# A change to a kernel

A Trainium2 kernel in Tile for eight cores. Each change is traced through the code before it is run; then its result is given, and at the end why.

## The inputs

From the reference program:

~~~python
D_MODEL = 1024
BATCH = 1
SEQ = 1024
DEPTH = 1
N_HEADS = 8
HEAD_DIM = 64
ATTN_WIDTH = N_HEADS * HEAD_DIM
IDX_HEADS = 8
IDX_DIM = 64
TOPK_MAX = 256
Q_BLOCK = 64
POOL_WIDTH = D_MODEL - ATTN_WIDTH
POOL_WINDOWS = (2, 4, 8, 16)
N_POOL_GROUPS = len(POOL_WINDOWS)
POOL_GROUP_DIM = POOL_WIDTH // N_POOL_GROUPS
D_FF = -(-8 * D_MODEL // (3 * 256)) * 256
ROPE_THETA = 10000.0
LN_EPS = 1e-5
ALPHA = (2.0 * DEPTH) ** 0.25
BETA = (8.0 * DEPTH) ** -0.25
N_MOD = 6
IN_SPLITS = (ATTN_WIDTH, ATTN_WIDTH, ATTN_WIDTH, POOL_WIDTH,
             IDX_HEADS * IDX_DIM, IDX_DIM, IDX_HEADS)
W_IN_COLS = sum(IN_SPLITS)
kernel_name = "hymba_dsa_pool_deepnorm_adaln"
_drawn_inputs = setup_float32
def setup_float32(seed: int = 0) -> dict:
    key = jax.random.key(0)
    ks = jax.random.split(key, 16)
    f32 = jnp.float32
    x = jax.random.normal(ks[0], (BATCH, SEQ, D_MODEL), f32)
    c = jax.random.normal(ks[1], (BATCH, D_MODEL), f32)
    w_mod = jax.random.normal(ks[2], (DEPTH, D_MODEL, N_MOD * D_MODEL), f32) * (0.5 * D_MODEL ** -0.5)
    b_mod = 0.02 * jax.random.normal(ks[3], (DEPTH, N_MOD * D_MODEL), f32)
    col_scale = np.concatenate([
        np.full(ATTN_WIDTH, 1.0), np.full(ATTN_WIDTH, 1.0),
        np.full(ATTN_WIDTH, BETA), np.full(POOL_WIDTH, BETA),
        np.full(IDX_HEADS * IDX_DIM, 1.0), np.full(IDX_DIM, 1.0), np.full(IDX_HEADS, 1.0)
    ]).astype(np.float32) * (D_MODEL ** -0.5)
    w_in = jax.random.normal(ks[4], (DEPTH, D_MODEL, W_IN_COLS), f32) * jnp.asarray(col_scale)
    w_pool = jax.random.normal(ks[5], (DEPTH, N_POOL_GROUPS, POOL_GROUP_DIM, POOL_GROUP_DIM), f32) * (POOL_GROUP_DIM ** -0.5)
    pool_scale = 1.0 + 0.1 * jax.random.normal(ks[6], (DEPTH, POOL_WIDTH), f32)
    w_o = jax.random.normal(ks[7], (DEPTH, D_MODEL, D_MODEL), f32) * (BETA * D_MODEL ** -0.5)
    ln1_g = 1.0 + 0.02 * jax.random.normal(ks[8], (DEPTH, D_MODEL), f32)
    ln1_b = 0.02 * jax.random.normal(ks[9], (DEPTH, D_MODEL), f32)
    w_gate = jax.random.normal(ks[10], (DEPTH, D_MODEL, D_FF), f32) * (D_MODEL ** -0.5)
    w_up = jax.random.normal(ks[11], (DEPTH, D_MODEL, D_FF), f32) * (BETA * D_MODEL ** -0.5)
    w_down = jax.random.normal(ks[12], (DEPTH, D_FF, D_MODEL), f32) * (BETA * D_FF ** -0.5)
    ln2_g = 1.0 + 0.02 * jax.random.normal(ks[13], (DEPTH, D_MODEL), f32)
    ln2_b = 0.02 * jax.random.normal(ks[14], (DEPTH, D_MODEL), f32)
    return {"x": x, "c": c, "w_mod": w_mod, "b_mod": b_mod, "w_in": w_in,
            "w_pool": w_pool, "pool_scale": pool_scale, "w_o": w_o,
            "ln1_g": ln1_g, "ln1_b": ln1_b, "w_gate": w_gate, "w_up": w_up,
            "w_down": w_down, "ln2_g": ln2_g, "ln2_b": ln2_b}
def setup_float32(seed=0):
    import zlib
    import numpy as np
    out = dict(_drawn_inputs(seed))
    spreads = {}
    factors = {'b_mod': 8.0,
     'pool_scale': 8.0,
     'ln1_g': 8.841,
     'ln1_b': 8.357,
     'ln2_g': 7.54,
     'ln2_b': 7.87}
    for name, (base, spread) in spreads.items():
        noise = np.random.default_rng([zlib.crc32(name.encode()), seed]).standard_normal(out[name].shape)
        drawn = base * np.exp(spread * noise) if base else spread * noise
        out[name] = __import__('jax').numpy.asarray(drawn.astype(out[name].dtype))
    for name, factor in factors.items():
        out[name] = (out[name] * factor).astype(out[name].dtype)
    return out
def setup_inputs():
    return {k: jnp.asarray(v).astype(jnp.bfloat16) for k, v in setup_float32(0).items()}
~~~

## The kernel

This version passes the check below. Parts that the changes do not touch are left out, as marked.

~~~python
import numpy as np
import ml_dtypes
import concourse.bass as bass
from concourse import mybir
from concourse.libnrt import PhysicalAddress, get_dma_mask_from_physical, logical_to_physical_core_id
from concourse.kernels.custom_comms.operand import DstId, remote_transfer
from statistics import NormalDist
from contextlib import ExitStack
BF = mybir.dt.bfloat16
F32 = mybir.dt.float32
I16 = mybir.dt.int16
I32 = mybir.dt.int32
A = mybir.AluOpType
AF = mybir.ActivationFunctionType
AX = mybir.AxisListType
ET = mybir.EngineType
RG = [list(range(8))]
ALPHA = 2.0 ** 0.25
EPS = 1e-5
WINS = (2, 4, 8, 16)
BW = 8192
NIT = 10
def input_shard_spec():
    return {}
def _tables():
# ... lines 26 to 32 left out
    for r in range(8):
# ... lines 34 to 43 left out
        pool[r, :, 0, :] *= np.tile((tok[:, None] // 128 == tok[None, :] // 128), (1, 4))
# ... lines 45 to 55 left out
    rot = np.zeros((128, 128), np.float32)
# ... lines 57 to 62 left out
    ident = np.zeros((128, 2, 128), np.float32)
    ident[:, 0] = np.eye(128)
    ident[:, 1] = rot
    i8 = np.tile(np.arange(1, 9, dtype=np.float32)[None, None], (8, 128, 1))
    return (pool.astype(bf), cap.astype(bf), csT.astype(bf), ident.astype(bf),
            np.concatenate([row, i8], 2).astype(np.float32))
def kernel(tc, ins, outs):
# ... lines 70 to 81 left out
    mm = nc.tensor.matmul
    V, S, G = nc.vector, nc.scalar, nc.gpsimd
    st = ExitStack()
    with st:
        P = st.enter_context(tc.sbuf_pool(name="P", bufs=1))
        ps = st.enter_context(tc.psum_pool(name="ps", bufs=1))
        st.enter_context(tc.manual_schedule(engines={ET.PE, ET.Activation, ET.DVE, ET.Pool, ET.SP}))
        def bank(shape=(128, 512), dt=F32):
            return ps.tile(list(shape), dt, name="mm", tag="mm", bufs=5)
        def w8(name, shape):
            return P.tile(list(shape), BF, name=name, tag="W8", bufs=9)
        def t_(name, shape, dt=BF, **kw):
            return P.tile(list(shape), dt, name=name, **kw)
        cT = t_("cT", [128, 8])
        la(out=cT[:], in_=ins["c"][0].rearrange("(k p) -> p k", p=128))
        ident = t_("ident", [128, 2, 128])
# ... lines 98 to 102 left out
        def wm_tile(n):
            return P.tile([128, 8, 256], BF, name=n, tag="wm", bufs=2)
        brow = t_("brow", [1, 3, 256])
        hb = pid % 2
        goff = pid * 256 + 2048 + (pid // 4) * 2048
        def ld_mod(t, i, off):
            for k in range(0, 8, 2):
                ld(out=t[:, k:k + 2, :], in_=wmod_d[:, k:k + 2, bass.ds(off, 256)])
            ld(out=brow[:, i, :], in_=ins["b_mod"][0:1, bass.ds(off, 256)])
        def ld_win(t, c0, n=512):
            for k in range(8):
                ld(out=t[:, k, :], in_=win_d[:, k, c0:c0 + n])
        wmA = wm_tile("wmA")
        ld_mod(wmA, 0, pid * 256)
        x_own = t_("x_own", [128, 1024])
        xj = x_d.rearrange("(j q) d -> j q d", q=128)
        for k in range(2):
            ld(out=x_own[:, 512 * k:512 * k + 512], in_=xj[:, bass.ds(pid * 16, 16), 512 * k:512 * k + 512])
        cs = t_("cs", [128, 2, 128])
        for k in range(2, 8):
            ld(out=w_ia[:, k, :], in_=win_d[:, k, 2048:2632])
        ld(out=cs[:], in_=T_cs[bass.ds(pid, 1), :, :, :].rearrange("o p a b -> (o p) a b"))
        w_k, w_v, w_q, w_u = [w8(n, (128, 8, 512)) for n in ("w_k", "w_v", "w_q", "w_u")]
        ld_win(w_k, 512)
        rowt = t_("rowt", [128, 13], F32)
        ld(out=rowt[:], in_=T_row[bass.ds(pid, 1), :, :].rearrange("o p a -> (o p) a"))
        cap = t_("cap", [128, 1024], tag="e6", bufs=1)
        ld_win(w_v, 1024)
        for k in range(2):
            ld(out=cap[:, 512 * k:512 * k + 512], in_=T_cap[bass.ds(pid, 1), :, 512 * k:512 * k + 512].rearrange("o p a -> (o p) a"))
        wmG = wm_tile("wmG")
        ld_mod(wmG, 1, goff)
        ld_win(w_q, 0)
        wo = t_("wo", [128, 8, 1024])
        wo_d = ins["w_o"][0].rearrange("(k p) n -> p k n", p=128)
        def ld_wo(ks):
            for k in ks:
                for s in range(2):
                    ld(out=wo[:, k, 512 * s:512 * s + 512], in_=wo_d[:, k, 512 * s:512 * s + 512])
        x_prev = t_("x_prev", [128, 1024], tag="e2", bufs=1)
        xo = x_d[112:1008, :].rearrange("(j q) d -> j q d", q=128)
        ptab = t_("ptab", [128, 2, 512], tag="e3", bufs=1)
        for k in range(2):
            c = slice(512 * k, 512 * k + 512)
            ld(out=x_prev[0:16, c], in_=x_d[bass.ds(((pid + 7) % 8) * 16, 16), c])
            ld(out=x_prev[16:128, c], in_=xo[:, bass.ds(pid * 16, 16), c])
            ld(out=ptab[:, k, :], in_=T_pool[bass.ds(pid, 1), :, k, :].rearrange("o p b -> (o p) b"))
        wpool = t_("wpool", [128, 4, 128])
        psc = t_("psc", [128, 4])
        gTb = t_("gTb", [128, 2, 8])
        gb = t_("gb", [128, 4, 1024])
# ... lines 154 to 160 left out
        wmB = wm_tile("wmB")
        ld_mod(wmB, 2, pid * 256 + 3072)
        kA = w8("kA", (128, 8, 4, 128))
        hp = w8("hp", (128, 8, 512))
# ... lines 165 to 167 left out
        NT = (4, 4, 3)
        wg, wu, wd = [], [], []
        def ld_ffn():
            for i, n in enumerate(NT):
                wg.append(w8(f"wg{i}", (128, 8, 128 * n)))
                wu.append(w8(f"wu{i}", (128, 8, 128 * n)))
                for t, d in ((wg[i], wgd), (wu[i], wud)):
                    for k in range(8):
                        ld(out=t[:, k, :], in_=d[:, k, bass.ds(hb * 1408 + 512 * i, 128 * n)])
                if i == 0:
                    for e, nm in enumerate(("ln1_g", "ln1_b")):
                        ld(out=gb[:, e, :], in_=ins[nm][0:1, :].broadcast_to([128, 1024]))
            for i, n in enumerate(NT):
                wd.append(w8(f"wd{i}", (128, n, 1024)))
                for m in range(n):
                    for s in range(2):
                        ld(out=wd[i][:, m, 512 * s:512 * s + 512], in_=wdd[:, bass.ds(hb * 11 + 4 * i + m, 1), 512 * s:512 * s + 512].rearrange("p o n -> p (o n)"))
            for i, n in enumerate(("ln2_g", "ln2_b")):
                ld(out=gb[:, 2 + i, :], in_=ins[n][0:1, :].broadcast_to([128, 1024]))
        def allgather(dst, src, pat, **sizes):
            with tc.collective(replica_groups=RG, shared_outs=[dst], sems=1) as cc:
                (rs,) = cc.sems
                n = cc.remote_dma_broadcast_einops(dst, src, remote_sem=rs, repeat=pat, sizes=sizes or None)
                cc.wait_inc(rs, n, acquire=[dst])
        half = t_("half", [128, 1], F32)
        G.memset(half[:], -0.5)
        zw = t_("zw", [128, 512], tag="rl", bufs=4)
        G.memset(zw[:], 0.0)
        hp5 = t_("hp5", [128, 1], F32)
        G.memset(hp5[:], 0.5)
        one1 = t_("one1", [1, 128])
        G.memset(one1[:], 1.0)
        ridx = t_("ridx", [128, 1024], F32)
# ... lines 201 to 206 left out
        pT = P.tile([128, 8, 8, 128], BF, name="pT", tag="big16")
        for j in range(1, 8):
            G.memset(pT[:, j, :, 0:16 * j], 0.0)
        vA = t_("vA", [128, 8, 8, 65])
        vn = t_("vn", [128, 8, 65])
# ... lines 212 to 214 left out
        S.activation(out=sc[:, 0, :], in_=cT[:], func=AF.Exp, scale=-1.0)
        V.tensor_scalar(out=sc[:, 1, :], in0=sc[:, 0, :], scalar1=1.0, scalar2=None, op0=A.add)
        V.reciprocal(out=sc[:, 2, :], in_=sc[:, 1, :])
        V.tensor_tensor(out=scb[:], in0=sc[:, 2, :], in1=cT[:], op=A.mult)
        scbb = t_("scbb", [128, 8, 128])
        def warm(n):
            pz = bank()
            for _ in range(n):
                mm(pz[:], lhsT=zw[:, 0:128], rhs=zw[:], start=True, stop=True)
        def mod_cols(w, i, dst, ev):
            pm = bank()
            for c in range(2):
                for k in range(8):
                    mm(pm[:, c:c + 1], lhsT=w[:, k, 128 * c:128 * c + 128], rhs=scb[:, k:k + 1], start=k == 0, stop=False)
                mm(pm[:, c:c + 1], lhsT=brow[:, i, 128 * c:128 * c + 128], rhs=one1[:, 0:1], start=False, stop=True)
            mine = t_(f"mine{i}", [128, 2], F32)
            ev(mine[:], pm[:, 0:2])
            allgather(dst[:], mine[:], "R p f -> S p R f")
        S.copy(scbb[:], scb[:].unsqueeze(2).broadcast_to([128, 8, 128]))
        warm(6)
        modT = t_("modT", [128, 8, 2], F32)
        mod_cols(wmA, 0, modT, V.tensor_copy)
        mT = modT[:].rearrange("p r c -> p (r c)")
        ptr = [ps.tile([128, 1024], BF, name="ptr", tag="tr"), bank((128, 1024), BF)]
        for a in range(2):
            for k in range(4):
                nc.tensor.transpose(ptr[a][:, 128 * k:128 * k + 128], x_own[:, 512 * a + 128 * k:512 * a + 128 * k + 128], ident[:, 0, :])
        warm(5)
        s1p = t_("s1p", [128, 8], F32)
        V.tensor_scalar(out=s1p[:], in0=mT[:, 8:16], scalar1=1.0, scalar2=None, op0=A.add)
        hT = t_("hT", [128, 8, 128], tag="e5", bufs=1)
        for k in range(4):
            V.tensor_scalar(out=hT[:, k, :], in0=ptr[0][:, 128 * k:128 * k + 128], scalar1=s1p[:, k:k + 1], scalar2=mT[:, k:k + 1], op0=A.mult, op1=A.add)
            S.activation(out=hT[:, 4 + k, :], in_=ptr[1][:, 128 * k:128 * k + 128], func=AF.Identity, scale=s1p[:, 4 + k:5 + k], bias=mT[:, 4 + k:5 + k])
        ikw = t_("ikw", [128, 8, 2, 64], tag="e0", bufs=1)
        for k in range(0, 8, 2):
            V.tensor_copy(ikw[:, k:k + 2, :, :], w_ia[:, k:k + 2, 512:576].unsqueeze(2).broadcast_to([128, 2, 2, 64]))
        def proj(wf, ntile, nm):
            pq = bank()
            for m in range(ntile):
                for k in range(8):
                    mm(pq[:, 128 * m:128 * m + 128], lhsT=wf(k, m), rhs=hT[:, k, :], start=k == 0, stop=k == 7)
            n = 128 * ntile
            raw = t_(nm + "_raw", [128, ntile, 128], tag="raw", bufs=2)
            S.copy(raw[:].rearrange("p m t -> p (m t)"), pq[:, :n])
            return raw
        def rot(raw, ntile):
            pr = bank()
            mm(pr[:, :128 * ntile], lhsT=ident[:, 1, :], rhs=raw[:].rearrange("p m t -> p (m t)"), start=True, stop=True)
            return pr[:, :128 * ntile].rearrange("p (m t) -> p m t", t=128)
        def combine(E, raw, pr, ntile, nm, dst):
            t1 = t_(nm + "_t1", [128, ntile, 128], tag="rt1", bufs=2)
            t2 = t_(nm + "_t2", [128, ntile, 128], tag="rt2", bufs=2)
            E.tensor_tensor(out=t1[:], in0=raw[:], in1=cs[:, 0:1, :].broadcast_to([128, ntile, 128]), op=A.mult)
            E.tensor_tensor(out=t2[:], in0=pr, in1=cs[:, 1:2, :].broadcast_to([128, ntile, 128]), op=A.mult)
            E.tensor_tensor(out=dst[:], in0=t1[:], in1=t2[:], op=A.add)
        def pool_rope(raw, nm, dst):
            pr = rot(raw, 4)
            prs = t_(nm + "_prs", [128, 4, 128], tag="prs", bufs=1)
            S.copy(prs[:], pr)
            combine(G, raw, prs[:], 4, nm, dst)
        ikT = t_("ikT", [128, 1, 128])
        ik_raw = proj(lambda k, m: ikw[:, k, :, :].rearrange("p a d -> p (a d)"), 1, "ik")
        pqi2 = [bank((128, 256)) for _ in range(2)]
        def iq_tiles(ms):
            for m in ms:
                for k in range(8):
                    mm(pqi2[m // 2][:, 128 * (m % 2):128 * (m % 2) + 128], lhsT=w_ia[:, k, 128 * m:128 * m + 128], rhs=hT[:, k, :], start=k == 0, stop=k == 7)
        iq_tiles((0,))
        ik_pr = rot(ik_raw, 1)
        combine(V, ik_raw, ik_pr, 1, "ik", ikT)
        ikA = t_("ikA", [128, 8, 128], tag="e7", bufs=1)
        allgather(ikA[:], ikT[:, 0, :], "R p f -> S p R f")
        iq_tiles((1,))
        iq_raw = t_("iq_raw", [128, 4, 128], tag="raw", bufs=2)
        iqv = iqZ[:].rearrange("p (m a) t -> p m a t", a=2)
        def iq_finish(c):
            m0 = 2 * c
            S.copy(iq_raw[:, m0:m0 + 2, :].rearrange("p m t -> p (m t)"), pqi2[c][:])
            pr = bank((128, 256))
            mm(pr[:], lhsT=ident[:, 1, :], rhs=iq_raw[:, m0:m0 + 2, :].rearrange("p m t -> p (m t)"), start=True, stop=True)
            t1 = t_(f"iqt1{c}", [128, 2, 128], tag="rt1", bufs=2)
            t2 = t_(f"iqt2{c}", [128, 2, 128], tag="rt2", bufs=2)
            V.tensor_tensor(out=t1[:], in0=iq_raw[:, m0:m0 + 2, :], in1=cs[:, 0:1, :].broadcast_to([128, 2, 128]), op=A.mult)
            V.tensor_tensor(out=t2[:], in0=pr[:].rearrange("p (m t) -> p m t", t=128), in1=cs[:, 1:2, :].broadcast_to([128, 2, 128]), op=A.mult)
            for a in range(2):
                p = slice(64 * a, 64 * a + 64)
                V.tensor_tensor(out=iqv[p, m0:m0 + 2, a, :], in0=t1[p, :, :], in1=t2[p, :, :], op=A.add)
            for a in range(2):
                p = slice(64 * a, 64 * a + 64)
                S.copy(iqB[p, m0:m0 + 2, 64 * a:64 * a + 64], iqv[p, m0:m0 + 2, a, 64:128])
        pw = bank()
        iw = t_("iw", [128, 8], F32)
        iwL = t_("iwL", [64, 8], F32)
        dg = t_("dg", [128, 8, 128], tag="e4", bufs=1)
        iq_finish(0)
        for k in range(8):
            mm(pw[:, 0:8], lhsT=hT[:, k, :], rhs=w_ia[:, k, 576:584], start=k == 0, stop=k == 7)
        for k in range(8):
            mm(pw[0:64, 8:16], lhsT=hT[:, k, 64:128], rhs=w_ia[:, k, 576:584], start=k == 0, stop=k == 7)
        iq_tiles((2, 3))
        V.tensor_scalar(out=iw[:], in0=pw[:, 0:8], scalar1=1.0 / (8.0 * 8.0 ** 0.5), scalar2=None, op0=A.mult)
        V.tensor_scalar(out=iwL[:], in0=pw[0:64, 8:16], scalar1=1.0 / (8.0 * 8.0 ** 0.5), scalar2=None, op0=A.mult)
        def diag(h):
            V.tensor_scalar(out=dg[:, h, :], in0=ident[:, 0, :], scalar1=iw[:, h:h + 1], scalar2=None, op0=A.mult)
        def diagB(m):
            V.tensor_scalar(out=dgB[0:64, m, 64:128], in0=ident[0:64, 0, 0:64], scalar1=iwL[:, 2 * m:2 * m + 1], scalar2=None, op0=A.mult)
            V.tensor_scalar(out=dgB[64:128, m, 64:128], in0=ident[64:128, 0, 64:128], scalar1=iw[64:128, 2 * m + 1:2 * m + 2], scalar2=None, op0=A.mult)
        for h in range(3):
            diag(h)
        kT = t_("kT", [128, 4, 128])
        k_raw = proj(lambda k, m: w_k[:, k, 128 * m:128 * m + 128], 4, "k")
        iq_finish(1)
        sc0 = ps.tile([128, 512], F32, name="sc0", tag="big", bufs=2)
        sc1 = ps.tile([128, 512], F32, name="sc1", tag="big", bufs=2)
        ikV = ikA[:].rearrange("p r (j i) -> p j r i", i=16)
        tk = t_("tk", [128, 64], F32)
        c1 = lambda i: tk[:, i:i + 1]
        bst = t_("bst", [128, 8], F32)
        rls = {}
        seq = [(0, h) for h in range(8)] + [(1, m) for m in range(4)]
        def qk(n):
            s, h = seq[n]
            pl = bank()
            mm(pl[:], lhsT=(iqB if s else iqZ)[:, h, :], rhs=ikV[:, 4 * s:4 * s + 4, :, :], start=True, stop=True)
            rl = t_("rl", [128, 512], tag="rl", bufs=4)
            if n % 2 == 0 or n == 9:
                S.activation(out=rl[:], in_=pl[:], func=AF.Relu)
            else:
                V.tensor_scalar(out=rl[:], in0=pl[:], scalar1=0.0, scalar2=None, op0=A.max)
            rls[n] = rl
        def acc(n):
            s, h = seq[n]
            mm((sc1 if s else sc0)[:], lhsT=(dgB if s else dg)[:, h, :], rhs=rls[n][:], start=h == 0, stop=h == (3 if s else 7))
        LAG = 3
        pv_ = bank()
        for n in range(12):
            qk(n)
            if n + 3 < 8:
                diag(n + 3)
            if 4 <= n < 8:
                diagB(n - 4)
            if n >= LAG:
                acc(n - LAG)
            if n == 3:
                k_pr = rot(k_raw, 4)
                combine(V, k_raw, k_pr, 4, "k", kT)
                allgather(kA[:], kT[:], "R p m t -> S p R m t")
            if n == 7:
                for k in range(8):
                    mm(pv_[:], lhsT=hT[:, k, :], rhs=w_v[:, k, :], start=k == 0, stop=k == 7)
                S.copy(vn[:, :, 0:64], pv_[:].rearrange("p (h d) -> p h d", h=8))
                allgather(vA[:].rearrange("p j h d -> p j (h d)"), vn[:].rearrange("p h d -> p (h d)"), "R (j i) c -> S (R i) j c", j=8, i=16)
            if n == 8 + LAG:
                V.tensor_reduce(out=tk[:, 0:1], in_=sc0[:], axis=AX.X, op=A.max, apply_absolute_value=True)
                V.bn_stats(out=bst[:, 0:6], in_=sc0[:])
                V.bn_aggr(out=tk[:, 2:4], in_=bst[:, 0:6])
        for n in range(12 - LAG, 12):
            acc(n)
        G.tensor_tensor(out=c1(9), in0=c1(3), in1=hp5[:], op=A.pow)
        pg = bank()
        for k in range(8):
            mm(pg[:, 0:256], lhsT=scbb[:, k, :], rhs=wmG[:, k, :], start=k == 0, stop=False)
        mm(pg[:, 0:256], lhsT=one1[:], rhs=brow[:, 1, :], start=False, stop=True)
        gm = t_("gm", [128, 256])
        S.mul(gm[:], pg[:, 0:256], 1.0 / ALPHA)
        gates = t_("gates", [128, 8, 256])
        allgather(gates[:], gm[:], "R p f -> S p R f")
        gv = gates[:].rearrange("p r c -> p (r c)")
        kAr = t_("kAr", [128, 4, 8, 128])
        kV = kA[:].rearrange("p r m (j i) -> p m j r i", i=16)
        for m in range(4):
            G.tensor_copy(kAr[:, m, :, :].rearrange("p j (r i) -> p j r i", i=16), kV[:, m, :, :, :])
        q_raw = proj(lambda k, m: w_q[:, k, 128 * m:128 * m + 128], 4, "q")
        qT = t_("qT", [128, 4, 128])
        pool_rope(q_raw, "q", qT)
        V.tensor_reduce(out=c1(1), in_=sc1[:], axis=AX.X, op=A.max, apply_absolute_value=True)
        V.tensor_scalar(out=c1(4), in0=c1(1), scalar1=c1(0), scalar2=1e-30, op0=A.max, op1=A.max)
        V.tensor_tensor(out=c1(5), in0=c1(4), in1=rowt[:, 4:5], op=A.mult)
        V.reciprocal(out=c1(6), in_=c1(5))
        u = t_("u", [128, 1024], I16)
        cand = t_("cand", [128, 12], F32)
# ... lines 397 to 399 left out
        for a, z in enumerate((sc0, sc1)):
            c = slice(512 * a, 512 * a + 512)
            V.scalar_tensor_tensor(out=u[:, c], in0=z[:], scalar=c1(6), in1=cap[:, c], op0=A.mult, op1=A.min)
        G.tensor_scalar(out=c1(10), in0=c1(9), scalar1=rowt[:, 0:1], scalar2=c1(2), op0=A.mult, op1=A.add)
        G.tensor_scalar(out=c1(11), in0=c1(10), scalar1=c1(6), scalar2=-32000.0 + BW / 2, op0=A.mult, op1=A.max)
        G.tensor_scalar(out=g16[:], in0=c1(11), scalar1=32000.0 - BW / 2, scalar2=None, op0=A.min)
        G.tensor_copy(cand[:, 0:1], g16[:])
        G.tensor_scalar(out=c1(12), in0=cand[:, 0:1], scalar1=-BW / 2, scalar2=rowt[:, 1:2], op0=A.add, op1=A.mult)
        G.tensor_scalar(out=c1(34), in0=c1(12), scalar1=rowt[:, 2:3], scalar2=-1024.0, op0=A.add, op1=A.mult)
        ww = t_("ww", [128, 1024], F32, tag="f4", bufs=2)
        S.activation(out=ww[:], in_=u[:], func=AF.Relu, scale=1024.0, bias=c1(34))
        G.tensor_tensor(out=ww[:], in0=ww[:], in1=ridx[:], op=A.add)
        junk = t_("junk", [128, 1024], tag="e1", bufs=1)
        for it in range(NIT):
            stp = BW / 4.0 / 2.0 ** it
            V.tensor_scalar(out=junk[:], in0=u[:], scalar1=cand[:, it:it + 1], scalar2=0.0, op0=A.is_ge, op1=A.add, accum_out=cnt[:, it:it + 1])
            V.tensor_scalar(out=gs[:, it:it + 1], in0=cnt[:, it:it + 1], scalar1=255.5, scalar2=2.0 * stp, op0=A.is_ge, op1=A.mult)
            V.scalar_tensor_tensor(out=cand[:, it + 1:it + 2], in0=gs[:, it:it + 1], scalar=(-stp if it < NIT - 1 else 0.0), in1=cand[:, it:it + 1], op0=A.add, op1=A.add)
        hi = cand[:, NIT:NIT + 1]
        V.scalar_tensor_tensor(out=gs[:, 0:NIT], in0=cnt[:, 0:NIT], scalar=255.5, in1=cnt[:, 0:NIT], op0=A.is_lt, op1=A.mult)
        zc = t_("zc", [128, 1024], F32, tag="f4", bufs=2)
        V.scalar_tensor_tensor(out=zc[:], in0=u[:], scalar=hi, in1=ww[:], op0=A.is_lt, op1=A.mult)
        V.tensor_reduce(out=c1(14), in_=gs[:, 0:NIT], axis=AX.X, op=A.max)
        V.tensor_scalar(out=c1(15), in0=c1(14), scalar1=-1.0, scalar2=256.0, op0=A.mult, op1=A.add)
        V.max(out=tk[:, 16:24], in_=zc[:])
        V.scalar_tensor_tensor(out=tk[:, 24:32], in0=rowt[:, 5:13], scalar=c1(15), in1=tk[:, 16:24], op0=A.is_equal, op1=A.mult, accum_out=c1(32))
        V.scalar_tensor_tensor(out=c1(33), in0=c1(32), scalar=rowt[:, 1:2], in1=rowt[:, 3:4], op0=A.mult, op1=A.add)
        sel = t_("sel", [128, 1024], tag="e0", bufs=1)
        V.tensor_scalar(out=sel[:], in0=ww[:], scalar1=c1(33), scalar2=None, op0=A.is_ge)
        def expo(j):
            nq = 128 - 16 * j
            for g in range(2):
                pl = bank()
                for hh in range(4):
                    o = 64 * g
                    mm(pl[:, hh * nq:(hh + 1) * nq], lhsT=kAr[o:o + 64, hh, j, :], rhs=qT[o:o + 64, hh, 16 * j:128], start=True, stop=True)
                S.activation(out=pT[:, j, 4 * g:4 * g + 4, 16 * j:128], in_=pl[:, 0:4 * nq].rearrange("p (h t) -> p h t", h=4), func=AF.Exp, scale=0.125)
        def pooled(k):
            pp = bank()
            mm(pp[:], lhsT=x_own[:, 128 * k:128 * k + 128], rhs=ptab[:, 0, :], start=True, stop=False)
            mm(pp[:], lhsT=x_prev[:, 128 * k:128 * k + 128], rhs=ptab[:, 1, :], start=False, stop=True)
            S.activation(out=hp[:, k, :], in_=pp[:], func=AF.Copy, scale=s1p[:, k:k + 1])
        for j in range(3):
            pooled(j)
        for j in range(8):
            expo(j)
            if j < 5:
                pooled(j + 3)
        def scale_wo(E, ks):
            for k in ks:
                E.tensor_tensor(out=wo[:, k, :], in0=wo[:, k, :], in1=gv[:, 0:1024], op=A.mult)
        scale_wo(G, (4, 5, 6, 7))
        pu = bank()
        for g in range(4):
            for k in range(8):
                mm(pu[:, 128 * g:128 * g + 128], lhsT=w_u[:, k, 128 * g:128 * g + 128], rhs=hp[:, k, 128 * g:128 * g + 128], start=k == 0, stop=k == 7)
        puT = t_("puT", [128, 4, 128], tag="rl", bufs=4)
        S.copy(puT[:].rearrange("p g t -> p (g t)"), pu[:])
        po = bank()
        pscf = t_("pscf", [128, 4], F32)
        S.copy(pscf[:], psc[:])
        for g in range(4):
            mm(po[:, 128 * g:128 * g + 128], lhsT=wpool[:, g, :], rhs=puT[:, g, :], start=True, stop=True)
        catT = t_("catT", [128, 8, 128], tag="e7", bufs=1)
        for g in range(4):
            S.activation(out=catT[:, 4 + g, :], in_=po[:, 128 * g:128 * g + 128], func=AF.Copy, scale=pscf[:, g:g + 1])
        modB = t_("modB", [128, 8, 2], F32)
        mod_cols(wmB, 2, modB, S.copy)
        mB = modB[:].rearrange("p r c -> p (r c)")
        gT = t_("gT", [128, 2, 8], F32)
        g2p = t_("g2p", [128, 8], F32)
        b2p = t_("b2p", [128, 8], F32)
        scale_wo(G, (0, 1))
        sp2 = t_("sp2", [128, 8], F32)
        G.tensor_copy(gT[:], gTb[:])
        G.tensor_scalar(out=sp2[:], in0=mB[:, 8:16], scalar1=1.0, scalar2=None, op0=A.add)
        G.tensor_tensor(out=g2p[:], in0=gT[:, 0, :], in1=sp2[:], op=A.mult)
        G.tensor_tensor(out=b2p[:], in0=gT[:, 1, :], in1=sp2[:], op=A.mult)
        G.tensor_tensor(out=b2p[:], in0=b2p[:], in1=mB[:, 0:8], op=A.add)
        ld_ffn()
        pm_ = [ps.tile([128, 512], BF, name="pm_", tag="tr"), bank((128, 512), BF)]
        for j in range(8):
            nc.tensor.transpose(pm_[j // 4][:, 128 * (j % 4):128 * (j % 4) + 128], sel[:, 128 * j:128 * j + 128], ident[:, 0, :])
        mT_ = t_("mT_", [128, 8, 128], tag="e4", bufs=1)
        V.tensor_copy(mT_[:, 0:4, :].rearrange("p j t -> p (j t)"), pm_[0][:])
        S.copy(mT_[:, 4:8, :].rearrange("p j t -> p (j t)"), pm_[1][:])
        for j in range(8):
            nq = 128 - 16 * j
            V.tensor_tensor(out=pT[:, j, :, 16 * j:128], in0=pT[:, j, :, 16 * j:128], in1=mT_[:, j:j + 1, 16 * j:128].broadcast_to([128, 8, nq]), op=A.mult)
        z1 = [ps.tile([128, 512], F32, name=f"z1{a}", tag="big", bufs=2) for a in range(2)]
        for s in range(2):
            mm(z1[s][:], lhsT=ident[:, 0, :], rhs=x_own[:, 512 * s:512 * s + 512], start=True, stop=False)
            for m in (4, 5, 6, 7):
                mm(z1[s][:], lhsT=catT[:, m, :], rhs=wo[:, m, 512 * s:512 * s + 512], start=False, stop=False)
        pa = [bank((128, 4, 65)) for _ in range(2)]
        for h in range(8):
            for j in range(8):
                mm(pa[h // 4][:, h % 4, :], lhsT=pT[:, j, 4 * (h % 2) + h // 2, :], rhs=vA[:, j, h, :], start=j == 0, stop=j == 7)
        silu_t = t_("silu_t", [128, 1])
        S.activation(out=silu_t[:], in_=half[:], func=AF.Silu)
        scale_wo(V, (2, 3))
        rs = t_("rs", [128, 8], F32)
        at = t_("at", [128, 8, 64], tag="rl", bufs=4)
        atf = at[:].rearrange("p h d -> p (h d)")
        pc = ps.tile([128, 1024], BF, name="pc", tag="tr")
        for g in range(2):
            V.reciprocal(out=rs[:, 4 * g:4 * g + 4], in_=pa[g][:, :, 64])
            V.tensor_tensor(out=at[:, 4 * g:4 * g + 4, :], in0=pa[g][:, :, 0:64], in1=rs[:, 4 * g:4 * g + 4].unsqueeze(2).broadcast_to([128, 4, 64]), op=A.mult)
            for m in (2 * g, 2 * g + 1):
                nc.tensor.transpose(pc[:, 128 * m:128 * m + 128], atf[:, 128 * m:128 * m + 128], ident[:, 0, :])
            S.copy(catT[:, 2 * g:2 * g + 2, :].rearrange("p m t -> p (m t)"), pc[:, 256 * g:256 * g + 256])
        for s in range(2):
            for m in (0, 1, 2, 3):
                mm(z1[s][:], lhsT=catT[:, m, :], rhs=wo[:, m, 512 * s:512 * s + 512], start=False, stop=m == 3)
        def ln_stats(z, nm):
            bs = t_(nm + "bs", [128, 2, 6], F32)
            mv = t_(nm + "mv", [128, 4], F32)
            for s in range(2):
                V.bn_stats(out=bs[:, s, :], in_=z[s][:])
            V.bn_aggr(out=mv[:, 0:2], in_=bs[:])
            V.tensor_scalar(out=mv[:, 2:3], in0=mv[:, 1:2], scalar1=EPS / ALPHA ** 2, scalar2=None, op0=A.add)
            G.tensor_tensor(out=mv[:, 3:4], in0=mv[:, 2:3], in1=half[:, 0:1], op=A.pow)
            return mv[:, 0:1], mv[:, 3:4]
        mu, rstd = ln_stats(z1, "l1")
        nb = t_("nb", [128, 1], F32)
        V.scalar_tensor_tensor(out=nb[:], in0=mu, scalar=-1.0, in1=rstd, op0=A.mult, op1=A.mult)
        n1 = [t_(f"n1_{a}", [128, 512]) for a in range(2)]
        S.activation(out=n1[1][:], in_=z1[1][:], func=AF.Identity, bias=nb[:], scale=rstd)
        V.tensor_scalar(out=n1[0][:], in0=z1[0][:], scalar1=mu, scalar2=rstd, op0=A.subtract, op1=A.mult)
        h2T = t_("h2T", [128, 8, 128], tag="e3", bufs=1)
        pn = [ps.tile([128, 1024], BF, name="pn", tag="tr"), bank((128, 1024), BF)]
# ... lines 531 to 538 left out
        al = P.tile([128, 4, 8, 256], BF, name="al", tag="big16")
        r1f = t_("r1f", [128, 1024], F32, tag="f4", bufs=2)
        r1 = t_("r1", [128, 1024], tag="e6", bufs=1)
        def route(arm, q):
            me = arm.logical
            base = me - me % 8
            src = arm.pa.phys
            dst = logical_to_physical_core_id(base + q, arm.node_id_4, trn_type="TRN2")
            m = get_dma_mask_from_physical(src, dst) if src != dst else 0xffff
            l = [e for e in range(16) if m >> e & 1][:8]
            assert len(l) == 8
            p = PhysicalAddress.from_phys(dst)
            return DstId(rid=p.rid, pnc=p.pnc), sum(1 << e for e in l)
        with tc.collective(replica_groups=RG, shared_outs=[h2P[:], part[:], al[:]], sems=8) as cc:
            hand = cc.remote_sem_update_broadcast(cc.sems[7]).ins
            def to_peer(src, dst, sem):
                for arm in tc.SwitchCoreId([ET.Pool]):
                    d, mask = route(arm, (arm.logical % 8) ^ 1)
                    cc.remote_dma_fused([remote_transfer(dst_ids=[d], dma_engine_mask=mask, remote_sem=sem.sem, src=src, dst=dst)])
# ... lines 558 to 591 left out
            z2 = [ps.tile([128, 512], F32, name=f"z2{a}", tag="big", bufs=2) for a in range(2)]
# ... lines 593 to 621 left out
~~~

## The check

Each version is built for the chip and then run in the instruction-level simulator with its race detector on. The run must end, and the outputs must be finite and agree with the reference within bounds. A version can fail by a data race, a semaphore race, a deadlock, NaN or inf, wrong values, a read of memory that it has not written, or a refusal by the build. The simulator fills memory that was never written with NaN and refuses most reads of bytes that still belong to an earlier tile. Tile gives a tile its slot at its first write; tiles of one tag take their slots in the order in which the code first writes them, while other ready work may be reordered; a deadlock over slots is found when the kernel is built. The race detector takes semaphore waits and drains, with what follows from them, as order. Queue order serves between TensorE's matmuls and transposes, except in the row-tile case below; on another engine it does not order a compute instruction's write after an earlier compute instruction's read, whatever the distance. It also counts as data races, when nothing orders them, two engines on one PSUM bank and 32-partition quadrant, reads included; two matmuls from different row tiles of one tiling mode into one bank and quadrant; and two Pool instructions in which different Q7 cores both read or both write the same 16 partitions, the cores being counted from each operand's start partition. A wait on an engine's compute instruction covers its earlier compute instructions. Most reads of SBUF or PSUM bytes last written under another tensor's name are refused, padding included.

## Change 1, to the kernel above

~~~diff
--- before.py
+++ after.py
@@ -127,12 +127,12 @@
         rowt = t_("rowt", [128, 13], F32)
         ld(out=rowt[:], in_=T_row[bass.ds(pid, 1), :, :].rearrange("o p a -> (o p) a"))
         cap = t_("cap", [128, 1024], tag="e6", bufs=1)
-        ld_win(w_v, 1024)
+        wmG = wm_tile("wmG")
+        ld_mod(wmG, 1, goff)
         for k in range(2):
             ld(out=cap[:, 512 * k:512 * k + 512], in_=T_cap[bass.ds(pid, 1), :, 512 * k:512 * k + 512].rearrange("o p a -> (o p) a"))
-        wmG = wm_tile("wmG")
-        ld_mod(wmG, 1, goff)
         ld_win(w_q, 0)
+        ld_win(w_v, 1024)
         wo = t_("wo", [128, 8, 1024])
         wo_d = ins["w_o"][0].rearrange("(k p) n -> p k n", p=128)
         def ld_wo(ks):
@@ -231,15 +231,16 @@
             ev(mine[:], pm[:, 0:2])
             allgather(dst[:], mine[:], "R p f -> S p R f")
         S.copy(scbb[:], scb[:].unsqueeze(2).broadcast_to([128, 8, 128]))
-        warm(6)
+        warm(9)
         modT = t_("modT", [128, 8, 2], F32)
         mod_cols(wmA, 0, modT, V.tensor_copy)
         mT = modT[:].rearrange("p r c -> p (r c)")
+        warm(3)
         ptr = [ps.tile([128, 1024], BF, name="ptr", tag="tr"), bank((128, 1024), BF)]
         for a in range(2):
             for k in range(4):
                 nc.tensor.transpose(ptr[a][:, 128 * k:128 * k + 128], x_own[:, 512 * a + 128 * k:512 * a + 128 * k + 128], ident[:, 0, :])
-        warm(5)
+        warm(4)
         s1p = t_("s1p", [128, 8], F32)
         V.tensor_scalar(out=s1p[:], in0=mT[:, 8:16], scalar1=1.0, scalar2=None, op0=A.add)
         hT = t_("hT", [128, 8, 128], tag="e5", bufs=1)
@@ -268,11 +269,6 @@
             E.tensor_tensor(out=t1[:], in0=raw[:], in1=cs[:, 0:1, :].broadcast_to([128, ntile, 128]), op=A.mult)
             E.tensor_tensor(out=t2[:], in0=pr, in1=cs[:, 1:2, :].broadcast_to([128, ntile, 128]), op=A.mult)
             E.tensor_tensor(out=dst[:], in0=t1[:], in1=t2[:], op=A.add)
-        def pool_rope(raw, nm, dst):
-            pr = rot(raw, 4)
-            prs = t_(nm + "_prs", [128, 4, 128], tag="prs", bufs=1)
-            S.copy(prs[:], pr)
-            combine(G, raw, prs[:], 4, nm, dst)
         ikT = t_("ikT", [128, 1, 128])
         ik_raw = proj(lambda k, m: ikw[:, k, :, :].rearrange("p a d -> p (a d)"), 1, "ik")
         pqi2 = [bank((128, 256)) for _ in range(2)]
@@ -288,9 +284,10 @@
         iq_tiles((1,))
         iq_raw = t_("iq_raw", [128, 4, 128], tag="raw", bufs=2)
         iqv = iqZ[:].rearrange("p (m a) t -> p m a t", a=2)
+        def iq_copy(c):
+            S.copy(iq_raw[:, 2 * c:2 * c + 2, :].rearrange("p m t -> p (m t)"), pqi2[c][:])
         def iq_finish(c):
             m0 = 2 * c
-            S.copy(iq_raw[:, m0:m0 + 2, :].rearrange("p m t -> p (m t)"), pqi2[c][:])
             pr = bank((128, 256))
             mm(pr[:], lhsT=ident[:, 1, :], rhs=iq_raw[:, m0:m0 + 2, :].rearrange("p m t -> p (m t)"), start=True, stop=True)
             t1 = t_(f"iqt1{c}", [128, 2, 128], tag="rt1", bufs=2)
@@ -307,12 +304,15 @@
         iw = t_("iw", [128, 8], F32)
         iwL = t_("iwL", [64, 8], F32)
         dg = t_("dg", [128, 8, 128], tag="e4", bufs=1)
+        iq_copy(0)
+        iq_tiles((2,))
         iq_finish(0)
+        iq_tiles((3,))
+        iq_copy(1)
         for k in range(8):
             mm(pw[:, 0:8], lhsT=hT[:, k, :], rhs=w_ia[:, k, 576:584], start=k == 0, stop=k == 7)
         for k in range(8):
             mm(pw[0:64, 8:16], lhsT=hT[:, k, 64:128], rhs=w_ia[:, k, 576:584], start=k == 0, stop=k == 7)
-        iq_tiles((2, 3))
         V.tensor_scalar(out=iw[:], in0=pw[:, 0:8], scalar1=1.0 / (8.0 * 8.0 ** 0.5), scalar2=None, op0=A.mult)
         V.tensor_scalar(out=iwL[:], in0=pw[0:64, 8:16], scalar1=1.0 / (8.0 * 8.0 ** 0.5), scalar2=None, op0=A.mult)
         def diag(h):
@@ -323,7 +323,6 @@
         for h in range(3):
             diag(h)
         kT = t_("kT", [128, 4, 128])
-        k_raw = proj(lambda k, m: w_k[:, k, 128 * m:128 * m + 128], 4, "k")
         iq_finish(1)
         sc0 = ps.tile([128, 512], F32, name="sc0", tag="big", bufs=2)
         sc1 = ps.tile([128, 512], F32, name="sc1", tag="big", bufs=2)
@@ -338,7 +337,7 @@
             pl = bank()
             mm(pl[:], lhsT=(iqB if s else iqZ)[:, h, :], rhs=ikV[:, 4 * s:4 * s + 4, :, :], start=True, stop=True)
             rl = t_("rl", [128, 512], tag="rl", bufs=4)
-            if n % 2 == 0 or n == 9:
+            if n % 2 == 0 or n == 11:
                 S.activation(out=rl[:], in_=pl[:], func=AF.Relu)
             else:
                 V.tensor_scalar(out=rl[:], in0=pl[:], scalar1=0.0, scalar2=None, op0=A.max)
@@ -346,8 +345,20 @@
         def acc(n):
             s, h = seq[n]
             mm((sc1 if s else sc0)[:], lhsT=(dgB if s else dg)[:, h, :], rhs=rls[n][:], start=h == 0, stop=h == (3 if s else 7))
+        def gate_rows():
+            pg = bank()
+            for k in range(8):
+                mm(pg[:, 0:256], lhsT=scbb[:, k, :], rhs=wmG[:, k, :], start=k == 0, stop=False)
+            mm(pg[:, 0:256], lhsT=one1[:], rhs=brow[:, 1, :], start=False, stop=True)
+            S.mul(gm[:], pg[:, 0:256], 1.0 / ALPHA)
+            allgather(gates[:], gm[:], "R p f -> S p R f")
+        gm = t_("gm", [128, 256])
+        gates = t_("gates", [128, 8, 256])
+        gv = gates[:].rearrange("p r c -> p (r c)")
+        kAr = t_("kAr", [128, 4, 8, 128])
+        kV = kA[:].rearrange("p r m (j i) -> p m j r i", i=16)
+        qT = t_("qT", [128, 4, 128])
         LAG = 3
-        pv_ = bank()
         for n in range(12):
             qk(n)
             if n + 3 < 8:
@@ -356,41 +367,29 @@
                 diagB(n - 4)
             if n >= LAG:
                 acc(n - LAG)
-            if n == 3:
+            if n == 2:
+                k_raw = proj(lambda k, m: w_k[:, k, 128 * m:128 * m + 128], 4, "k")
+            if n == 4:
                 k_pr = rot(k_raw, 4)
                 combine(V, k_raw, k_pr, 4, "k", kT)
+                gate_rows()
                 allgather(kA[:], kT[:], "R p m t -> S p R m t")
-            if n == 7:
-                for k in range(8):
-                    mm(pv_[:], lhsT=hT[:, k, :], rhs=w_v[:, k, :], start=k == 0, stop=k == 7)
-                S.copy(vn[:, :, 0:64], pv_[:].rearrange("p (h d) -> p h d", h=8))
-                allgather(vA[:].rearrange("p j h d -> p j (h d)"), vn[:].rearrange("p h d -> p (h d)"), "R (j i) c -> S (R i) j c", j=8, i=16)
-            if n == 8 + LAG:
+            if n == 10:
                 V.tensor_reduce(out=tk[:, 0:1], in_=sc0[:], axis=AX.X, op=A.max, apply_absolute_value=True)
                 V.bn_stats(out=bst[:, 0:6], in_=sc0[:])
                 V.bn_aggr(out=tk[:, 2:4], in_=bst[:, 0:6])
+                V.tensor_scalar(out=c1(0), in0=c1(0), scalar1=1e-30, scalar2=None, op0=A.max)
         for n in range(12 - LAG, 12):
             acc(n)
-        G.tensor_tensor(out=c1(9), in0=c1(3), in1=hp5[:], op=A.pow)
-        pg = bank()
-        for k in range(8):
-            mm(pg[:, 0:256], lhsT=scbb[:, k, :], rhs=wmG[:, k, :], start=k == 0, stop=False)
-        mm(pg[:, 0:256], lhsT=one1[:], rhs=brow[:, 1, :], start=False, stop=True)
-        gm = t_("gm", [128, 256])
-        S.mul(gm[:], pg[:, 0:256], 1.0 / ALPHA)
-        gates = t_("gates", [128, 8, 256])
-        allgather(gates[:], gm[:], "R p f -> S p R f")
-        gv = gates[:].rearrange("p r c -> p (r c)")
-        kAr = t_("kAr", [128, 4, 8, 128])
-        kV = kA[:].rearrange("p r m (j i) -> p m j r i", i=16)
         for m in range(4):
             G.tensor_copy(kAr[:, m, :, :].rearrange("p j (r i) -> p j r i", i=16), kV[:, m, :, :, :])
+        G.tensor_tensor(out=c1(9), in0=c1(3), in1=hp5[:], op=A.pow)
         q_raw = proj(lambda k, m: w_q[:, k, 128 * m:128 * m + 128], 4, "q")
-        qT = t_("qT", [128, 4, 128])
-        pool_rope(q_raw, "q", qT)
+        q_pr = rot(q_raw, 4)
+        q_prs = t_("q_prs", [128, 4, 128], tag="prs", bufs=1)
+        S.copy(q_prs[:], q_pr)
         V.tensor_reduce(out=c1(1), in_=sc1[:], axis=AX.X, op=A.max, apply_absolute_value=True)
-        V.tensor_scalar(out=c1(4), in0=c1(1), scalar1=c1(0), scalar2=1e-30, op0=A.max, op1=A.max)
-        V.tensor_tensor(out=c1(5), in0=c1(4), in1=rowt[:, 4:5], op=A.mult)
+        V.scalar_tensor_tensor(out=c1(5), in0=c1(1), scalar=c1(0), in1=rowt[:, 4:5], op0=A.max, op1=A.mult)
         V.reciprocal(out=c1(6), in_=c1(5))
         u = t_("u", [128, 1024], I16)
         cand = t_("cand", [128, 12], F32)
@@ -407,8 +406,7 @@
         G.tensor_scalar(out=c1(12), in0=cand[:, 0:1], scalar1=-BW / 2, scalar2=rowt[:, 1:2], op0=A.add, op1=A.mult)
         G.tensor_scalar(out=c1(34), in0=c1(12), scalar1=rowt[:, 2:3], scalar2=-1024.0, op0=A.add, op1=A.mult)
         ww = t_("ww", [128, 1024], F32, tag="f4", bufs=2)
-        S.activation(out=ww[:], in_=u[:], func=AF.Relu, scale=1024.0, bias=c1(34))
-        G.tensor_tensor(out=ww[:], in0=ww[:], in1=ridx[:], op=A.add)
+        combine(G, q_raw, q_prs[:], 4, "q", qT)
         junk = t_("junk", [128, 1024], tag="e1", bufs=1)
         for it in range(NIT):
             stp = BW / 4.0 / 2.0 ** it
@@ -439,16 +437,19 @@
             mm(pp[:], lhsT=x_own[:, 128 * k:128 * k + 128], rhs=ptab[:, 0, :], start=True, stop=False)
             mm(pp[:], lhsT=x_prev[:, 128 * k:128 * k + 128], rhs=ptab[:, 1, :], start=False, stop=True)
             S.activation(out=hp[:, k, :], in_=pp[:], func=AF.Copy, scale=s1p[:, k:k + 1])
-        for j in range(3):
+        for j in range(8):
             pooled(j)
-        for j in range(8):
-            expo(j)
-            if j < 5:
-                pooled(j + 3)
+            if j == 5:
+                S.activation(out=ww[:], in_=u[:], func=AF.Relu, scale=1024.0, bias=c1(34))
+                G.tensor_tensor(out=ww[:], in0=ww[:], in1=ridx[:], op=A.add)
+        pv_ = bank()
+        for k in range(8):
+            mm(pv_[:], lhsT=hT[:, k, :], rhs=w_v[:, k, :], start=k == 0, stop=k == 7)
+        S.copy(vn[:, :, 0:64], pv_[:].rearrange("p (h d) -> p h d", h=8))
+        allgather(vA[:].rearrange("p j h d -> p j (h d)"), vn[:].rearrange("p h d -> p (h d)"), "R (j i) c -> S (R i) j c", j=8, i=16)
         def scale_wo(E, ks):
             for k in ks:
                 E.tensor_tensor(out=wo[:, k, :], in0=wo[:, k, :], in1=gv[:, 0:1024], op=A.mult)
-        scale_wo(G, (4, 5, 6, 7))
         pu = bank()
         for g in range(4):
             for k in range(8):
@@ -465,11 +466,30 @@
             S.activation(out=catT[:, 4 + g, :], in_=po[:, 128 * g:128 * g + 128], func=AF.Copy, scale=pscf[:, g:g + 1])
         modB = t_("modB", [128, 8, 2], F32)
         mod_cols(wmB, 2, modB, S.copy)
+        scale_wo(G, (0, 1, 2, 3))
+        for j in range(4):
+            expo(j)
+        pgc = ps.tile([128, 8, 128], BF, name="pgc", tag="tr")
+        for k in range(8):
+            nc.tensor.transpose(pgc[:, k, :], gv[:, 128 * k:128 * k + 128], ident[:, 0, :])
+        gcol = t_("gcol", [128, 8], F32)
+        S.copy(gcol[:], pgc[:, :, 0])
+        mixP = t_("mixP", [128, 8, 128], tag="e5", bufs=1)
+        for c in range(2):
+            pmx = bank()
+            for b in range(4):
+                nb_ = 4 * c + b
+                for m in (4, 5, 6, 7):
+                    mm(pmx[:, 128 * b:128 * b + 128], lhsT=wo[:, m, 128 * nb_:128 * nb_ + 128], rhs=catT[:, m, :], start=m == 4, stop=m == 7)
+            for b in range(4):
+                nb_ = 4 * c + b
+                S.activation(out=mixP[:, nb_, :], in_=pmx[:, 128 * b:128 * b + 128], func=AF.Copy, scale=gcol[:, nb_:nb_ + 1])
+        for j in range(4, 8):
+            expo(j)
         mB = modB[:].rearrange("p r c -> p (r c)")
         gT = t_("gT", [128, 2, 8], F32)
         g2p = t_("g2p", [128, 8], F32)
         b2p = t_("b2p", [128, 8], F32)
-        scale_wo(G, (0, 1))
         sp2 = t_("sp2", [128, 8], F32)
         G.tensor_copy(gT[:], gTb[:])
         G.tensor_scalar(out=sp2[:], in0=mB[:, 8:16], scalar1=1.0, scalar2=None, op0=A.add)
@@ -489,15 +509,14 @@
         z1 = [ps.tile([128, 512], F32, name=f"z1{a}", tag="big", bufs=2) for a in range(2)]
         for s in range(2):
             mm(z1[s][:], lhsT=ident[:, 0, :], rhs=x_own[:, 512 * s:512 * s + 512], start=True, stop=False)
-            for m in (4, 5, 6, 7):
-                mm(z1[s][:], lhsT=catT[:, m, :], rhs=wo[:, m, 512 * s:512 * s + 512], start=False, stop=False)
+            for b in range(4):
+                mm(z1[s][:, 128 * b:128 * b + 128], lhsT=mixP[:, 4 * s + b, :], rhs=ident[:, 0, :], start=False, stop=False)
         pa = [bank((128, 4, 65)) for _ in range(2)]
         for h in range(8):
             for j in range(8):
                 mm(pa[h // 4][:, h % 4, :], lhsT=pT[:, j, 4 * (h % 2) + h // 2, :], rhs=vA[:, j, h, :], start=j == 0, stop=j == 7)
         silu_t = t_("silu_t", [128, 1])
         S.activation(out=silu_t[:], in_=half[:], func=AF.Silu)
-        scale_wo(V, (2, 3))
         rs = t_("rs", [128, 8], F32)
         at = t_("at", [128, 8, 64], tag="rl", bufs=4)
         atf = at[:].rearrange("p h d -> p (h d)")
~~~

### Trace

1. The hunks in order.
 - Loads: `wmG` (tag `wm`, two slots) moves before `cap`. `w_v` moves after `w_q` (tag `W8`, nine slots).
 - Warm-ups become 9, 3 and 4 (tag `mm`, five banks; `zw`).
 - `pool_rope` goes.
 - `iq_copy` is split from `iq_finish` (`iq_raw`, `pqi2`); `iq_tiles` are interleaved.
 - `k_raw` moves to n == 2. The relu choice changes from n == 9 to n == 11.
 - `gate_rows` is new, called at n == 4; `gm`, `gates`, `kAr` and `qT` are named earlier.
 - `pv_` leaves the loop. The `sc0` statistics move from n == 11 to n == 10, with a clamp of `c1(0)`.
 - The q rope is written out; `c1(5)` is fused.
 - The two lines that write `ww` (tag `f4`, two slots) leave their place, and `combine(G, q_raw, ...)` takes it.
 - The pooled loop becomes eight trips and holds the `ww` lines at j == 5. The v projection follows it.
 - `scale_wo` becomes Pool only, over 0 to 3. `pgc` (tag `tr`), `gcol`, `mixP` (tag `e5`) and `pmx` are new, and `expo` is split 4 + 4.
 - `z1` takes `mixP` in place of `catT` 4 to 7.

2. Loads. First writes in `W8` now go `w_k`, `w_q`, `w_v`, `w_u`, then `kA`, `hp` and the nine FFN tiles. The first nine tiles fill the slots through `wg0`, `wu0`, `wg1`. The later ones come from `ld_ffn()`, which stands after the moved `pv_` matmuls, so `w_v` has its last reader before its slot is asked for again. `wmG` takes the second `wm` slot, and `wmB` waits for `wmA`, whose readers are in `mod_cols(wmA, 0, ...)`. No cycle.

3. Warm-ups. `zw` holds one of four `rl` slots; rl0, rl1 and rl2 take the other three, and rl3 replaces `zw`. All printed warm calls precede rl3. Closed.

4. `raw` has two slots; its printed tiles are `ik_raw`, `iq_raw`, `k_raw`, `q_raw`. `iq_copy(0)` writes m 0 and 1 from `pqi2[0]` after `iq_tiles((0,))` and `((1,))`. `iq_copy(1)` writes m 2 and 3 after `((2,))` and `((3,))`. `iq_finish(1)` reads those. `k_raw` replaces `ik_raw`, long consumed by `combine(V, ik_raw, ...)`. Every read follows its write.

5. Score loop. At n = 2, `qk(2)`, then the k projection takes a bank and the copy frees it. At n = 4, `acc(1)` runs, then `rot` and `pg` take banks, each with its reader following. At n = 10, `acc(7)` has just run: `seq[7]` is (0, 7) with `stop` true, so `sc0` is complete before the reduce. At n = 11, `acc(8)` starts `sc1`, in its own `big` slot. The early statistics are sound.

6. The clamp. Previously `c1(4)` was the maximum of `c1(1)`, `c1(0)` and 1e-30, times `rowt[:, 4:5]`. Now `c1(0)` is floored first, and `op0=A.max, op1=A.mult` gives the same product. Is `c1(4)` read elsewhere in the printed lines? No printed reader remains.

7. `ww`: who writes it before its first read? After the change the code order is
 `ww = t_("ww", [128, 1024], F32, tag="f4", bufs=2)`, then `combine(G, q_raw, q_prs[:], 4, "q", qT)`, then the ten search trips. Those touch `u`, `cand`, `junk`, `cnt` and `gs`, and not `ww`. Next comes
 `V.scalar_tensor_tensor(out=zc[:], in0=u[:], scalar=hi, in1=ww[:], op0=A.is_lt, op1=A.mult)`.
 A little later `V.tensor_scalar(out=sel[:], in0=ww[:], ...)` reads it again. Only then are `expo` and `pooled` defined, and only then does the loop run; at j == 5 it executes `S.activation(out=ww[:], in_=u[:], func=AF.Relu, ...)` and the Pool add of `ridx`.

8. Could the order of the text be harmless, with ScalarE reaching j == 5 while VectorE searches? The intent looks like that: the search is long and ScalarE is idle. But dependencies are tracked through the history of accesses as the instructions are traced. When the `zc` line is traced, `ww` has no earlier writer, so no read-after-write edge is made. The later activation is instead a write after those two reads, and would be ordered behind them. Nothing places it before them.

9. Could another line fill `ww`? It has one `t_` call, and the two moved lines are its only printed writers. The omitted lines 397 to 399 stand before `ww` is created. The slot comes at the first write, so at the `zc` read the tile has no slot or written bytes at all. The two reads use 128 × 1024 fp32 never written under that name. Whether the tool objects while building or while simulating, the object of the complaint is the same unwritten read. If it were let through, NaN would flow into `zc` and `V.max`.

10. Could it surface as a deadlock instead? The write would wait for readers that wait for a slot. The printed text does not settle how a read without a slot is handled; the root remains the unwritten read.

11. The new mix. `pgc` is 8 × 128 bf16, 2 KiB, one bank; `tr` users follow in turn. `gm` is one row repeated over partitions, because `scbb` is broadcast, so column 0 of each transpose gives the gate for feature 128k + p. `pmx` is features by tokens, scaled per partition, and `mm(z1[s][:, 128*b...], lhsT=mixP..., rhs=ident...)` turns it back. The `start=True` matmul over the whole bank comes first, so the additions accumulate. `wo` rows 4 to 7 stay unscaled, as this needs.

12. `mixP` shares `e5` with `hT`. The last printed reader of `hT` is the `pv_` matmul, before `mixP` is written. Closed.

13. `expo` reads `kAr` and `qT`, both written by Pool earlier in the text; `vA` is gathered before the `pa` matmuls. Closed.

14. Weighing: the mix, the banks and the reordered tags close. The read of `ww` in the `zc` line, before any write of `ww`, is certain on every schedule and is met first. The forecast is a failure by a read of memory never written.

Verdict before the run: it reads memory that it has not written, or goes out of bounds (chance of passing: 3 in 100).

### Result

The version read memory that it had not written, or went out of bounds.

~~~text
concourse.bass_interp.WorkerFailure: Worker process crashed during simulation: 1 (exit code 1), 2 (exit code 1), 3 (exit code 1), 4 (exit code 1), 5 (exit code 1), 6 (exit code 1), 7 (exit code 1), 8 (exit code 1)
Worker 1 raised RuntimeError: Attempt to read data for sbuf tensor ww_637 (id: 91) accessed memory that's uninitialized
(The other workers' errors are in this exception's `raised`, and on stderr.)
~~~

## Trying a fix

Step 7 found this fault, and step 9 excludes another printed writer. The message from worker 1 names `ww_637` (id 91), the tile `ww` that the `zc` line reads before the moved activation is traced. The repair must trace both writes before that read.

~~~diff
--- before.py
+++ after.py
@@ -416,4 +416,14 @@
         hi = cand[:, NIT:NIT + 1]
         V.scalar_tensor_tensor(out=gs[:, 0:NIT], in0=cnt[:, 0:NIT], scalar=255.5, in1=cnt[:, 0:NIT], op0=A.is_lt, op1=A.mult)
+        def pooled(k):
+            pp = bank()
+            mm(pp[:], lhsT=x_own[:, 128 * k:128 * k + 128], rhs=ptab[:, 0, :], start=True, stop=False)
+            mm(pp[:], lhsT=x_prev[:, 128 * k:128 * k + 128], rhs=ptab[:, 1, :], start=False, stop=True)
+            S.activation(out=hp[:, k, :], in_=pp[:], func=AF.Copy, scale=s1p[:, k:k + 1])
+        for j in range(8):
+            pooled(j)
+            if j == 5:
+                S.activation(out=ww[:], in_=u[:], func=AF.Relu, scale=1024.0, bias=c1(34))
+                G.tensor_tensor(out=ww[:], in0=ww[:], in1=ridx[:], op=A.add)
         zc = t_("zc", [128, 1024], F32, tag="f4", bufs=2)
         V.scalar_tensor_tensor(out=zc[:], in0=u[:], scalar=hi, in1=ww[:], op0=A.is_lt, op1=A.mult)
@@ -433,14 +443,4 @@
                     mm(pl[:, hh * nq:(hh + 1) * nq], lhsT=kAr[o:o + 64, hh, j, :], rhs=qT[o:o + 64, hh, 16 * j:128], start=True, stop=True)
                 S.activation(out=pT[:, j, 4 * g:4 * g + 4, 16 * j:128], in_=pl[:, 0:4 * nq].rearrange("p (h t) -> p h t", h=4), func=AF.Exp, scale=0.125)
-        def pooled(k):
-            pp = bank()
-            mm(pp[:], lhsT=x_own[:, 128 * k:128 * k + 128], rhs=ptab[:, 0, :], start=True, stop=False)
-            mm(pp[:], lhsT=x_prev[:, 128 * k:128 * k + 128], rhs=ptab[:, 1, :], start=False, stop=True)
-            S.activation(out=hp[:, k, :], in_=pp[:], func=AF.Copy, scale=s1p[:, k:k + 1])
-        for j in range(8):
-            pooled(j)
-            if j == 5:
-                S.activation(out=ww[:], in_=u[:], func=AF.Relu, scale=1024.0, bias=c1(34))
-                G.tensor_tensor(out=ww[:], in0=ww[:], in1=ridx[:], op=A.add)
         pv_ = bank()
         for k in range(8):
~~~

The pooled loop now precedes `zc`, so both reads of `ww` get edges to the Pool add. The moved lines use TensorE, ScalarE and Pool, while the lines they pass use VectorE, so each engine keeps its order and `ww` still follows the sixth pooled copy. In `f4`, `ww` and `zc` take the two slots. The main risk is a second fault in the new mix or the regrouped banks, which the first stop hid. A pass is likely. Chance of passing: 80 in 100.

The patched version passed the check.

The pass confirms that both reads of `ww` now follow its writers, and that no second fault that the check reports stood behind the first; the patched version was not run on a chip. It cures the fault by program order, adds none beyond what those reads need, and gives up no part of the change: the `j == 5` place stays. The two hunks are one move and were run together.

## Why change 1 failed

The simulator stops at most reads of memory that was never written, this one included, and Tile takes dependencies from the order of the code, so a write traced later cannot feed an earlier read. Before the change both writers of `ww` stood directly after its `t_` call. A chip would be harmed: by the code's order `zc` and `sel` would use leftover bytes in place of the values that the two moved lines compute, so the selection would be wrong (not run).

The trace in hindsight. The forecast before the first run was right. Step 7 decided it, and step 9 confirmed that no other printed line fills `ww`. One sentence is off without touching the verdict. In step 6 the product with `rowt[:, 4:5]` was `c1(5)`, not `c1(4)`. The result settles step 9's doubt about where the tool objects and step 10's about a deadlock: the build produced a program and the simulator stopped it. Steps 2 to 6 and 11 to 13, which found the rest of the change sound, agree with the pass of the patched version. Step 2 rests partly on left-out lines, since the load of `w_u` is not printed, and step 3 covers only the printed `warm` calls.

To carry over. When a tile's producing lines are moved into a later loop, find every reader of that tile in code order and confirm that each now stands after the trip that writes it; an idle engine does not pull a later-traced write ahead of an earlier-traced read.
